# Two-layer network: state-space mixer, pooling mixer and gated expert layers

A Trainium2 kernel in Tile, and a series of changes to it. Each change is traced through the code, then its result is given.

Layer 0 runs `s5` and layer 1 runs `pool_mixer`; each ends in `out_proj`, which adds the projected result to ALPHA times `self.x` and normalises it, and each is followed by `peer`, which routes tokens to experts. The fp32 operands of `proj`, `out_proj` and `vprod` are split by ScalarE and VectorE (or GpSimd) into a high and a low F32R part, and three matmuls accumulate high-high, high-low and low-high in PSUM. Weights stream through the `Weights` class with three `wr`, two `wh` and two `wl` slots, while `out_proj` takes its weights from six rotating `wor` slots into sixteen separately named pairs. In `pool_mixer` a projection loop fills `cp` and `cs`, `windows(g)` computes the pooled values of chunks 2g and 2g + 1, and the closures it returns later write `pH` and `pL`, which a second loop over groups multiplies. Pools are opened and closed as stacks, and the framework derives all semaphores and slot releases from the accesses to each tile.

## The inputs

The reference program's inputs, by name, type and shape:

~~~text
x_prompt: float32 [1, 512, 1024]
x_sample: float32 [8, 8, 1024]
state_s5_re: float32 [8, 64, 64]
state_s5_im: float32 [8, 64, 64]
state_pool: float32 [8, 15, 1024]
state_ssd_conv: float32 [8, 3, 3072]
state_ssd: float32 [8, 32, 64, 128]
s5_w_in: float32 [1024, 1024]
s5_a_re: float32 [64, 64]
s5_a_im: float32 [64, 64]
s5_log_dt: float32 [64]
s5_b_re: float32 [64, 64, 16]
s5_b_im: float32 [64, 64, 16]
s5_c_re: float32 [64, 16, 64]
s5_c_im: float32 [64, 16, 64]
s5_d: float32 [1024]
s5_w_glu: float32 [1024, 1024]
s5_b_glu: float32 [1024]
s5_w_out: float32 [1024, 1024]
pool_w_in: float32 [1024, 1024]
pool_w_grp: float32 [4, 256, 256]
pool_scale: float32 [1024]
pool_w_out: float32 [1024, 1024]
cmlp_w_in: float32 [1024, 2048]
cmlp_b_in: float32 [2048]
cmlp_ln_g: float32 [1024]
cmlp_ln_b: float32 [1024]
cmlp_w_s: float32 [4, 128, 128]
cmlp_b_s: float32 [4, 128]
cmlp_w_out: float32 [1024, 1024]
ssd_w_in: float32 [1024, 5152]
ssd_conv_w: float32 [4, 3072]
ssd_conv_b: float32 [3072]
ssd_dt_bias: float32 [32]
ssd_a_log: float32 [32]
ssd_d: float32 [32]
ssd_norm_g: float32 [2048]
ssd_w_out: float32 [2048, 1024]
ln1_g: float32 [2, 1024]
ln1_b: float32 [2, 1024]
ln2_g: float32 [2, 1024]
ln2_b: float32 [2, 1024]
peer_w_q: float32 [2, 1024, 2048]
peer_keys: float32 [2, 8, 2, 128, 128]
peer_u: float32 [2, 16384, 1024]
peer_v: float32 [2, 16384, 1024]
~~~

## The kernel

This version passes the check below. Parts that the changes do not touch are left out, as marked.

~~~python
from contextlib import ExitStack
import numpy as np
import concourse.bass as bass
import concourse.tile as tile
from concourse import mybir
F32 = mybir.dt.float32
F32R = mybir.dt.float32r
F16 = mybir.dt.float16
I32 = mybir.dt.int32
U32 = mybir.dt.uint32
AF = mybir.ActivationFunctionType
OP = mybir.AluOpType
X = mybir.AxisListType.X
PSUM = bass.MemoryType.PSUM
DRAM = bass.MemoryType.DRAM
D = 1024
KD = 8
SEQ = 512
NB = 8
TS = 64
NT = SEQ + TS
NC = 72
ND = 384
NX = 640
ALPHA = float(4.0 ** 0.25)
EPS = 1e-5
MAGIC = 12582912.0
GS = 16384.0
STEP = -1.0
NG = 12
CR0, CR, GC, PRE = -10.0, (7.5, 7.5), (2.25, 2.25), 1
NPL = 44
XB, WS, WG = 5, (3, 2), 2
VL = (43, 44, 45)
ORDER = [a for a in range(128) if (a + 1) * NPL // 128 > a * NPL // 128]
ORDER += [a for a in range(128) if a not in ORDER]
OFF = [0, 16, 24, 29, 33, 36, 38, 40] + list(range(42, 50))
class Weights:
    def __init__(self, k, pool, srcs):
        self.k, self.pool, self.srcs = k, pool, srcs
        self.raw, self.hl = {}, {}
        self.nl = self.nh = self.ns = self.nu = 0
    def load(self, n):
        while self.nl < min(n, len(self.srcs)):
            src, nk = self.srcs[self.nl][:2]
            t = self.pool.tile([128, KD, 128], F32, name="wr", bufs=3)
            self.k.nc.sync.dma_start(t[:, :nk], src)
            self.raw[self.nl] = t[:, :nk]
            self.nl += 1
    def high(self, n):
        while self.nh < min(n, len(self.srcs)):
            self.load(self.nh + 1)
            nk = self.srcs[self.nh][1]
            h = self.pool.tile([128, KD, 128], F32R, name="wh", bufs=2)
            self.k.nc.scalar.activation(h[:, :nk], self.raw[self.nh], AF.Copy)
            self.hl[self.nh] = [h]
            self.nh += 1
    def split(self, n):
        self.high(n)
        while self.ns < min(n, len(self.srcs)):
            nk = self.srcs[self.ns][1]
            h, l = self.hl[self.ns][0], self.pool.tile([128, KD, 128], F32R, name="wl", bufs=2)
            e = self.k.nc.gpsimd if self.srcs[self.ns][2:] else self.k.nc.vector
            e.tensor_tensor(l[:, :nk], self.raw.pop(self.ns), h[:, :nk].bitcast(F32), op=OP.subtract)
            self.hl[self.ns].append(l)
            self.ns += 1
    def next(self, ahead=1):
        self.split(self.nu + 1)
        self.load(self.nu + 3)
        w = self.hl.pop(self.nu)
        self.nu += 1
        return w
    def next_raw(self):
        if self.nh > self.nu:
            return None
        self.load(self.nu + 3)
        w = self.raw.pop(self.nu)
        self.nu += 1
        self.nh = self.ns = self.nu
        return w
    def ahead(self, low=True):
        self.high(self.nu + 1)
        if low:
            self.split(self.nu + 1)
        self.load(self.nu + 3)
class K:
    def __init__(self, tc, I, O, dbg=None):
        self.tc, self.nc, self.I, self.O, self.dbg = tc, tc.nc, I, O, dbg or {}
        self.st, self.pre = {}, []
    def mm(self, out, lhsT, rhs, start, stop):
        self.nc.tensor.matmul(out, lhsT, rhs, start=start, stop=stop)
    def split(self, h, l, src):
        self.nc.scalar.activation(h, src, AF.Copy)
        self.nc.vector.tensor_tensor(l, src, h.bitcast(F32), op=OP.subtract)
    def pool(self, st, name, **kw):
        kw = dict(bufs=1, side="right", reuse_waits="tile") | kw
        return st.enter_context(self.tc.tile_pool(name=name, **kw))
    def ps(self):
        return self.psa.tile([128, 512], F32, name="pa")
    def psB(self):
        return self.psb.tile([128, 512], F32, name="pb")
    def run(self):
        with ExitStack() as ctx:
# ... lines 104 to 106 left out
            P = lambda name, bufs=1, **kw: ctx.enter_context(tc.tile_pool(name=name, bufs=bufs, **kw))
# ... lines 108 to 112 left out
            srcs = [(I["w_in"][m], KD) for m in range(KD)] + [(I["w_glu"][m], KD) for m in range(KD)]
            for layer in range(2):
                if layer:
                    srcs += [(I["pw_in"][m], KD) for m in range(KD)] + [(I["w_grp"][m], 2) for m in range(KD)]
                srcs += [(I["w_q"][layer, c], KD, "pool") for c in range(16)] + [(I["U"][layer, a], KD) for a in ORDER]
            self.W = Weights(self, wp, srcs)
            self.consts()
            self.pt = self.passthrough()
            for layer in range(2):
                self.s5() if layer == 0 else self.pool_mixer()
                self.peer(layer)
    def consts(self):
        nc, c = self.nc, self.const
        V, G = nc.vector, nc.gpsimd
        it = c.tile([128, 128], I32, name="it")
        G.iota(it, pattern=[[1, 128]], base=0, channel_multiplier=-1)
        self.ident = c.tile([128, 128], F32, name="ident")
        V.tensor_scalar(self.ident, it, 0.0, None, op0=OP.is_equal)
        self.fold = c.tile([128, 128], F32, name="fold")
        V.tensor_scalar(it, it, 63, None, op0=OP.bitwise_and)
        V.tensor_scalar(self.fold, it, 0.0, None, op0=OP.is_equal)
        self.diag = c.tile([128, 16], F32, name="diag")
        V.tensor_scalar(it[:, :16], it[:, :16], 15, None, op0=OP.bitwise_and)
        V.tensor_scalar(self.diag, it[:, :16], 0.0, None, op0=OP.is_equal)
    def route_consts(self, c):
        nc = self.nc
        V, G = nc.vector, nc.gpsimd
        it2 = c.tile([128, 16], I32, name="it2")
        G.iota(it2, pattern=[[1, 16]], base=0, channel_multiplier=0)
        self.off = c.tile([128, 2, 16], F16, name="off")
        for r in range(16):
            G.memset(self.off[:, 0, r:r + 1], float(OFF[r]))
            G.memset(self.off[:, 1, r:r + 1], float(OFF[r] - (OFF[r - 1] if r else 0)))
        self.iota16 = c.tile([128, 16], F16, name="iota16")
        V.tensor_copy(self.iota16, it2)
    def passthrough(self):
        nc, I, O = self.nc, self.I, self.O
        Q = nc.sync
        z = self.zp.tile([128, 512], F32, name="zero")
# ... lines 152 to 164 left out
    def proj(self, outs, w, xh, xl, nk=KD, k0=0, ks=None):
        h, l = w
        for k in ks or range(nk):
            for i, (a, b) in enumerate(((h, xh), (h, xl), (l, xh))):
                for o, sl in outs:
                    self.mm(o, a[:, k, :], b[:, k0 + k, sl], k == 0 and i == 0, k == nk - 1 and i == 2)
    def exp_(self, out, x, p, tag):
        V = self.nc.vector
        n = x.shape[1]
        m, r, q = (p.tile([128, n], F32, name=f"{tag}{i}") for i in range(3))
        ti = p.tile([128, n], I32, name=f"{tag}i")
        yield V.tensor_scalar(r, x, 88.0, -87.0, op0=OP.min, op1=OP.max)
        yield V.tensor_scalar(m, r, 1.4426950408889634, MAGIC, op0=OP.mult, op1=OP.add)
        yield V.tensor_scalar(m, m, MAGIC, None, op0=OP.subtract)
# ... lines 179 to 186 left out
    def sincos(self, sn, cs, ang, p):
        V = self.nc.vector
        n = ang.shape[1]
        m, r, z, s, c = (p.tile([128, n], F32, name=f"sc{i}") for i in range(5))
# ... lines 191 to 198 left out
        for i in range(1, 18):
            f.append(f[-1] * i)
        V.tensor_scalar(s, z, -1.0 / f[15], None, op0=OP.mult)
        yield V.tensor_scalar(c, z, 1.0 / f[16], None, op0=OP.mult)
# ... lines 203 to 211 left out
    def s5(self):
        tc, nc, I, O = self.tc, self.nc, self.I, self.O
        V, G, A, S = nc.vector, nc.gpsimd, nc.scalar, nc.sync
        R0, R1, R2, R3, R4, LB, L0, L1 = (ExitStack() for _ in range(8))
        p0 = self.pool(R0, "s5a")
        p1 = self.pool(R1, "s5b")
        p2 = self.pool(R2, "s5c")
        small = lambda n: p2.tile([128, 64], F32, name=n)
        ldt, lr, li = small("ldt"), small("lr"), small("li")
        A.dma_start(ldt, I["ldt"]); A.dma_start(lr, I["lam_r"]); A.dma_start(li, I["lam_i"])
        b1, b2, c1, c2 = (p2.tile([128, 64, 16], F32, name=k) for k in ("b1", "b2", "c1", "c2"))
        xH = p2.tile([128, KD, NT], F32R, name="x0H"); xL = p2.tile([128, KD, NT], F32R, name="x0L")
        xraw = {}
        def xload(k):
            xraw[k] = p2.tile([128, NT], F32, name="xraw", bufs=XB)
            S.dma_start(xraw[k], I["xT0"][:, k, :])
        xload(0)
        self.W.load(1)
        for k in range(1, XB):
            xload(k)
        PW = p0.tile([128, 9, 2, 64], F32, name="PW")
        CL = p1.tile([128, 64, 9, 16], F32, name="CL")
        BT = LB.enter_context(tc.tile_pool(name="s5t", bufs=1, reuse_waits="tile")).tile([128, 64, 128], F32, name="BT")
        bb = p1.tile([128, 64, 16], F32, name="bb")
        U8 = p1.tile([128, 64, NC], F32, name="U8")
        tg = p2.tile([128, 4, 9, 16], F32, name="tg")
        bc = lambda a: a[:, :, None].to_broadcast([128, a.shape[1], 16])
        def cmul(E, outr, outi, ar, ai, b_r, b_i, t):
            E.tensor_tensor(outr, ar, b_r, op=OP.mult)
            E.tensor_tensor(t, ai, b_i, op=OP.mult)
            E.tensor_tensor(outr, outr, t, op=OP.subtract)
            E.tensor_tensor(outi, ar, b_i, op=OP.mult)
            E.tensor_tensor(t, ai, b_r, op=OP.mult)
            E.tensor_tensor(outi, outi, t, op=OP.add)
        def powered(E, jobs, a, b, last):
            def args(e, w):
                n, k = e.stop - e.start, len(range(9)[w])
                sh = [128, n, k, 16]
                pw = [PW[:, w, r, e].rearrange("p s e -> p e s")[:, :, :, None].to_broadcast(sh) for r in range(2)]
                return pw, [t[:, e, None, :].to_broadcast(sh) for t in (a, b)]
            todo = [(o, t) + args(e, w) for o, t, e, w in jobs]
            for o, t, pw, ab in todo:
                E.tensor_tensor(o, pw[0], ab[0], op=OP.mult)
            for o, t, pw, ab in todo:
                E.tensor_tensor(t, pw[1], ab[1], op=OP.mult)
            for o, t, pw, ab in todo:
                E.tensor_tensor(o, o, t, op=last)
        def params():
# ... lines 260 to 262 left out
            V.tensor_tensor(t1, li, li, op=OP.mult)
            for i, _ in enumerate(self.exp_(dt, ldt, p2, "e")):
                if i == 1:
                    V.tensor_tensor(den, den, t1, op=OP.add)
# ... lines 267 to 271 left out
            V.tensor_tensor(ang, li, dt, op=OP.mult)
            ex = self.exp_(mag, lad, p2, "e")
            for i, _ in enumerate(self.sincos(sn, cs, ang, p2)):
                next(ex, None)
                if i % 3 == 2:
# ... lines 277 to 284 left out
            tmp = p2.tile([128, 4, 8, 16], F32, name="BL", bufs=4).rearrange("p a b c -> p a (b c)")[:, :, :64]
# ... lines 286 to 294 left out
            def taps(E, e0, t):
                e = slice(e0, e0 + 4)
                powered(E, [(CL[:, e], t, e, slice(0, 9))], c1, c2, OP.subtract)
# ... lines 298 to 311 left out
            for h in range(2):
                e = slice(32 * h, 32 * h + 32)
                BL = p2.tile([128, 4, 8, 16], F32, name="BL", bufs=4)
# ... lines 315 to 322 left out
            def turn(q, BL):
                for i in range(2):
                    o = self.psB()
                    for a in range(4):
                        nc.tensor.transpose(o[:, 128 * a:128 * a + 128], BL[i][:, a].rearrange("p s j -> p (s j)"), self.ident)
                    e = 8 * q + 4 * i
                    A.activation(BT[:, e:e + 4, :].rearrange("p a b -> p (a b)"), o, AF.Copy)
            last = None
            for q in range(8):
                BL, tb = ([p2.tile([128, 4, n, 16], F32, name=k, bufs=m)[:, :, :8] for _ in range(2)] for k, n, m in (("BL", 8, 4), ("tb", 9, 2)))
# ... lines 333 to 340 left out
            for e0 in range(4 * NG, 64, 4):
                taps(V, e0, p2.tile([128, 4, 9, 16], F32, name="tb", bufs=2))
                yield
        par = params()
        for k in range(KD):
            self.split(xH[:, k, :], xL[:, k, :], xraw[k])
            if k + XB < KD:
                xload(k + XB)
            if k == 1:
                self.W.load(2)
            if k == 4:
                for t, n in ((b1, "b1"), (b2, "b2"), (c1, "c1"), (c2, "c2")):
                    S.dma_start(t, I[n])
            if k == 0:
                self.W.split(1)
            next(par)
        du = self.dram.tile([D, NT], F32, name="du")
        duv = du.rearrange("(g j) (s c) -> s j g c", j=16, s=8)
        for m in range(KD):
            w = self.W.next()
            o = [self.ps(), self.ps()]
            self.proj([(o[q][:, :288], slice(288 * q, 288 * q + 288)) for q in range(2)], w, xH, xL)
            self.W.ahead()
            uT = p2.tile([128, NT], F32, name="xraw", bufs=XB)
            for q in range(2):
                A.activation(uT[:, 288 * q:288 * q + 288], o[q][:, :288], AF.Copy)
            A.dma_start(du[128 * m:128 * m + 128, :], uT)
            for _ in range(3):
                next(par, None)
# ... lines 370 to 375 left out
        R2.close()
        p2 = self.pool(R2, "s5d")
        HS = p2.tile([128, 73, 2, 32], F32, name="HS")
        SS = p2.tile([128, 8, 2, 32], F32, name="SS")
        S.dma_start(HS[:, :8].rearrange("p a b c -> p (a b c)"), I["h0"])
        G.memset(HS[:, 8], 0.0)
        dk = p2.tile([128, 32], F32, name="dk"); dm = p2.tile([128, 32, 16], F32, name="dm")
# ... lines 383 to 385 left out
        Tb = [p3.tile([128, 16, 128], F32, name=f"T{q}") for q in range(3)]
        for q in range(3):
            G.memset(Tb[q], 0.0)
        def toeplitz(q):
            BR = p3.tile([128, 2, 8, 4, 16], F32, name="BR")
# ... lines 391 to 393 left out
            KT = p3.tile([128, 8, 128], F32, name="KT", bufs=2)
# ... lines 395 to 417 left out
        H2 = self.pool(R4, "s5h").tile([128, 73, 2, 32], F32, name="H2")
        AP = p2.tile([128, 8, 2, 2, 32], F32, name="AP")
        tap = p2.tile([128, 4, 32], F32, name="tap")
# ... lines 421 to 431 left out
        def swap(sl):
            for ri in range(2):
                for par in range(2):
                    d, s = H2[64 * ri:64 * ri + 64, sl, par], HS[64 * par:64 * par + 64, sl, ri]
                    if ri == par:
                        A.activation(d, s, AF.Copy)
                    else:
                        S.dma_start(d, s)
        def steps(jobs):
            ws = []
            for dst, h, si, a1, a2 in jobs:
                n = h.shape[1]
                hr = h[:, :, ::-1, :]
                w1, w2 = (p2.tile([128, 8, 2, 32], F32, name=k, bufs=2) for k in ("w1", "w2"))
                ws.append((w1[:, :n], w2[:, :n]))
                V.tensor_tensor(w1[:, :n], a1[:, None].to_broadcast([128, n, 2, 32]), h, op=OP.mult)
                V.tensor_tensor(w2[:, :n], a2[:, None].to_broadcast([128, n, 2, 32]), hr, op=OP.mult)
# ... lines 449 to 455 left out
        H = HS[:, 9:].rearrange("p (b r) k g -> p b r k g", r=8)
# ... lines 457 to 461 left out
        for q in range(0, 7, 2):
            qs = range(q, min(q + 2, 7))
            steps([(H[:, 1:, i], H[:, :7, 7], H[:, 1:, i], AP[:, i, 0], AP[:, i, 1]) for i in qs])
            for i in qs:
                swaps.append(lambda i=i: swap(slice(9 + i, 73, 8)))
        dy = self.dram.tile([D, 8, NC], F32, name="dy")
        gp_ = L0.enter_context(tc.tile_pool(name="s5g", bufs=1, reuse_waits="tile"))
        gg = gp_.tile([128, KD, NT], F32, name="gg")
        bgl = gp_.tile([128, KD], F32, name="bgl")
        HF = gp_.tile([128, 9, 2, 32], F32, name="HF")
        S.dma_start(bgl, I["s5_b_glu"])
        yT = {}
        def yload(m, p, n=2):
            yT[m] = p.tile([128, NT], F32, name="yT", bufs=n)
            S.dma_start(yT[m], dy[128 * m:128 * m + 128].rearrange("d t c -> d (t c)"))
        def gelu(m):
            A.activation(gg[:, m, :], yT.pop(m), AF.Gelu_apprx_tanh)
# ... lines 479 to 495 left out
        for g0 in range(0, 64, 8):
# ... lines 497 to 507 left out
            if g0 % 16 == 8:
                gs = slice(g0 - 8, g0 + 8)
                for m in range(max(0, g0 // 8 - 3), min(g0 // 8 - 1, 4)):
                    yload(m, gp_)
                    if m < 2:
# ... lines 513 to 517 left out
        per = self.per = self.ctx.enter_context(tc.tile_pool(name="per", bufs=1, side="right", reuse_waits="tile"))
        self.x = per.tile([128, 5, D], F32, name="x")
        self.xH = per.tile([128, KD, NX], F32R, name="xH")
        self.xL = per.tile([128, KD, NX], F32R, name="xL")
        oH, oL = self.xH, self.xL
        pw = self.pool(R0, "s5w")
        p5 = L1.enter_context(tc.tile_pool(name="s5f", bufs=1, reuse_waits="tile"))
        gH = p5.tile([128, KD, NT], F32R, name="gH"); gL = p5.tile([128, KD, NT], F32R, name="gL")
        for m in range(KD):
# ... lines 527 to 529 left out
            if m >= 2:
                gelu(m)
            self.split(gH[:, m], gL[:, m], gg[:, m, :])
            if m == 1:
                self.W.split(self.W.nu + 2)
        self.route_consts(per)
        def states():
            hf = HF.rearrange("p a r g -> p (a r) g")
            for a0, n in ((0, 2), (2, 4), (6, 4), (10, 4), (14, 4)):
                o = self.psB()
                for a in range(n):
                    nc.tensor.transpose(o[:32, 128 * a:128 * a + 128], hf[:, a0 + a, :], self.ident)
                hT = p5.tile([32, 4, 128], F32, name="hT", bufs=2)
                A.activation(hT[:, :n, :].rearrange("p a b -> p (a b)"), o[:32, :128 * n], AF.Copy)
                for a in range(n):
                    nm = "s5_re" if a % 2 == 0 else "s5_im"
                    dst = O[nm + "_p"][0] if a0 == 0 else O[nm + "_s"][(a0 + a - 2) // 2]
                    G.dma_start(dst.rearrange("(g r) p -> g (r p)", r=2), hT[:, a, :])
                yield
        def gate(m, o):
            s_ = p5.tile([128, 8, NC], F32, name="sg", bufs=2)
            for q in range(2):
                A.activation(s_[:, 4 * q:4 * q + 4, :].rearrange("p a b -> p (a b)"), o[q][:, :288], AF.Sigmoid, bias=bgl[:, m:m + 1])
            og = p5.tile([128, NC, 8], F32, name="og", bufs=2)
            V.tensor_tensor(og.rearrange("p c s -> p s c"), gg[:, m, :].rearrange("p (s c) -> p s c", s=8), s_, op=OP.mult)
            ogf = og.rearrange("p c s -> p (c s)")
            self.split(oH[:, m, :SEQ], oL[:, m, :SEQ], ogf[:, TS:])
            self.split(oH[:, m, SEQ:].rearrange("p (r t) -> p r t", r=2), oL[:, m, SEQ:].rearrange("p (r t) -> p r t", r=2),
                       ogf[:, None, :TS].to_broadcast([128, 2, TS]))
        last = None
        for m in range(KD):
# ... lines 561 to 576 left out
            if m == 1:
                S.dma_start(self.x, I["x0"])
                self.out_load(I["w_out"], 0, pw)
                fin = states()
            if m > 1:
                next(fin, None)
            if m == 6:
                self.out_split(WS[0], pw)
        gate(*last)
        L1.close()
        L0.close()
        self.out_proj(0)
        R0.close()
    def out_load(self, wsrc, layer, p):
        def part(i):
            t = p.tile([128, 512], F32, name="wor", bufs=6)
            self.nc.sync.dma_start(t, wsrc[i // KD, i % KD])
            return t
        parts = [part(i) for i in range(6)]
        ln = self.ln_load("ln1", layer, *(p.tile([128, D], F32, name=n) for n in ("gain", "bias")))
        self.wo = part, parts, ln, {}, p
    def out_split(self, n, p):
        part, parts, ln, hl, _ = self.wo
        while len(hl) < min(n, 16):
            i = len(hl)
            h = p.tile([128, 512], F32R, name=f"woh{i}")
            l = p.tile([128, 512], F32R, name=f"wol{i}")
            self.split(h, l, parts[i])
            hl[i] = (h, l)
            if len(parts) < 16:
                parts.append(part(len(parts)))
    def out_proj(self, layer):
        nc, I = self.nc, self.I
        oH, oL = self.xH, self.xL
        st = ExitStack()
        p = self.pool(st, f"wo{layer}")
        part, parts, ln, hl, _ = self.wo
        def res(tt):
            for half in range(2):
                o = self.ps()
                for k in range(KD):
                    self.out_split(8 * half + k + 3, p)
                    h, l = hl[8 * half + k]
                    a, b = oH[:, k, 128 * tt:128 * tt + 128], oL[:, k, 128 * tt:128 * tt + 128]
                    self.mm(o, a, h, k == 0, False)
                    self.mm(o, a, l, False, False)
                    self.mm(o, b, h, False, k == KD - 1)
                xs = self.x[:, tt, 512 * half:512 * half + 512]
                yield nc.vector.scalar_tensor_tensor(xs, xs, ALPHA, o, op0=OP.mult, op1=OP.add)
                yield self.stats(tt, half, p)
        self.norms(res, ln, p, lambda tt: None, True, False)
        if f"x1_{layer}" in self.dbg:
            nc.sync.dma_start(self.dbg[f"x1_{layer}"], self.x)
        st.close()
    def ln_load(self, name, layer, gain, bias):
        nc, I = self.nc, self.I
        nc.sync.dma_start(gain, I[name + "_g"][layer:layer + 1, :].to_broadcast([128, D]))
        nc.sync.dma_start(bias, I[name + "_b"][layer:layer + 1, :].to_broadcast([128, D]))
        return gain, bias
    def stats(self, tt, half, p):
        if half == 0:
            self.st[tt] = p.tile([128, 2, 6], F32, name=f"st{tt}")
        self.nc.vector.bn_stats(self.st[tt][:, half, :], self.x[:, tt, 512 * half:512 * half + 512])
    def layer_norm(self, tt, ln, p):
        V = self.nc.vector
        x = self.x[:, tt, :]
        v = p.tile([128, 5], F32, name="rs", bufs=2)
        ve, y, t, mv = v[:, 0:1], v[:, 1:2], v[:, 2:3], v[:, 3:5]
        yield V.bn_aggr(mv, self.st.pop(tt))
        yield V.tensor_scalar(ve, mv[:, 1:2], EPS, -0.5, op0=OP.add, op1=OP.mult)
        yi = y.bitcast(I32)
        yield V.scalar_tensor_tensor(x, x, mv[:, 0:1], ln[0], op0=OP.subtract, op1=OP.mult)
        yield V.tensor_scalar(yi, ve.bitcast(I32), 1, None, op0=OP.arith_shift_right)
        yield V.tensor_scalar(yi, yi, -1, 0x1ef759df, op0=OP.mult, op1=OP.add)
        for _ in range(3):
            yield V.scalar_tensor_tensor(t, y, ve, y, op0=OP.mult, op1=OP.mult)
            yield V.scalar_tensor_tensor(y, t, 1.5, y, op0=OP.add, op1=OP.mult)
        yield V.scalar_tensor_tensor(x, x, y, ln[1], op0=OP.mult, op1=OP.add)
    def early(self):
        w, o = self.W.next(), self.ps()
        self.proj([(o[:, :ND], slice(0, ND))], w, self.xH, self.xL)
        self.pre.append((w, o))
        if len(self.pre) == 1:
            self.W.ahead()
    def projected(self, n):
        if self.pre:
            w, o = self.pre.pop(0)
            outs = [(self.ps()[:, :NT - ND], slice(ND, NT))]
            self.proj(outs, w, self.xH, self.xL)
            outs.insert(0, (o[:, :ND], slice(0, ND)))
        else:
            outs = [(self.ps()[:, :b - a], slice(a, b)) for a, b in ((0, n), (n, NT))]
            self.proj(outs, self.W.next(), self.xH, self.xL)
        return outs
    def norms(self, res, ln, p, then, transposed, beside):
        run = {}
        def rest(tt):
            yield from self.layer_norm(tt, ln, p)
            then(tt)
            if transposed:
                yield from self.transpose_x(tt)
        for _ in res(0):
            pass
        for tt in range(5):
# ... lines 681 to 691 left out
            for _ in c:
                pass
            if transposed and tt > 2:
                self.early()
            run[tt] = a
        for _ in run[4]:
            pass
    def transpose_x(self, tt):
        cols = slice(128 * tt, 128 * tt + 128)
        q = []
        for k0 in (0, 4):
            q.append(self.psB())
            for k in range(4):
                self.nc.tensor.transpose(q[-1][:, 128 * k:128 * k + 128], self.x[:, tt, 128 * (k0 + k):128 * (k0 + k) + 128], self.ident)
            self.nc.scalar.activation(self.xH[:, k0:k0 + 4, cols], q[-1].rearrange("p (k t) -> p k t", k=4), AF.Copy)
        yield
        for k0, o in zip((0, 4), q):
            h = self.xH[:, k0:k0 + 4, cols]
            yield self.nc.vector.tensor_tensor(self.xL[:, k0:k0 + 4, cols], o.rearrange("p (k t) -> p k t", k=4), h.bitcast(F32), op=OP.subtract)
    def pool_mixer(self):
        tc, nc, I, O = self.tc, self.nc, self.I, self.O
        V, G, A, S = nc.vector, nc.gpsimd, nc.scalar, nc.sync
        st, st2 = ExitStack(), ExitStack()
        po_ = self.pool(st, "pmo")
        oH, oL = self.xH, self.xL
        sc = po_.tile([128, KD], F32, name="sc")
        S.dma_start(sc, I["pool_scale"])
        p = self.pool(st2, "pm")
        cp = p.tile([128, KD, 16 + SEQ], F32, name="cp")
        cs = p.tile([128, KD, NB, 24], F32, name="cs")
        sp = p.tile([128, KD, NB, 15], F32, name="sp")
        ci = p.tile([128, 16], I32, name="ci")
        G.iota(ci, pattern=[[1, 16]], base=1, channel_multiplier=0)
        S.dma_start(sp, I["pool_st"])
        S.dma_start(O["pool_s"][:, 0:7, :], I["state_pool"][:, 8:15, :])
        G.memset(cp[:, :, :16], 0.0)
        G.memset(cs[:, :, :, 0:1], 0.0)
        G.tensor_copy(cs[:, :, :, 1:16], sp)
        cf = p.tile([128, 16], F32, name="cf")
        rc = p.tile([128, 4, 16], F32, name="rc")
        V.tensor_copy(cf, ci)
        for g in range(4):
            V.tensor_scalar(rc[:, g, :], cf, float(2 << g), None, op0=OP.min)
        V.reciprocal(rc, rc)
        pH = p.tile([128, KD, NT], F32R, name="pH"); pL = p.tile([128, KD, NT], F32R, name="pL")
        def windows(g):
            ms, out = slice(2 * g, 2 * g + 2), []
            for buf, n, dst0 in ((cp, SEQ, 0), (cs, 8, SEQ)):
                sh = [128, 2, 16 + SEQ] if buf is cp else [128, 2, NB, 24]
                src, cut = buf[:, ms], lambda t, a, b: t[:, :, a:b] if buf is cp else t[:, :, :, a:b]
                cur = src
                for j in range(g + 1):
                    d = 1 << j
                    lo = 16 - ((2 << g) - (2 << j))
                    nx = p.tile(sh, F32, name=f"win{dst0}", bufs=2)
                    V.tensor_tensor(cut(nx, lo, 16 + n), cut(cur, lo, 16 + n), cut(cur, lo - d, 16 + n - d), op=OP.add)
                    cur = nx
                po = p.tile([128, 2, n] if buf is cp else [128, 2, NB, n], F32, name=f"po{dst0}", bufs=2)
                V.scalar_tensor_tensor(po, cut(cur, 16, 16 + n), 1.0 / (2 << g), cut(src, 16, 16 + n), op0=OP.mult, op1=OP.subtract)
                if buf is cp:
                    t = p.tile([128, 2, 16], F32, name="po16", bufs=2)
                    V.tensor_tensor(t, cur[:, :, 16:32], rc[:, g:g + 1, :].to_broadcast([128, 2, 16]), op=OP.mult)
                    V.tensor_tensor(po[:, :, :16], t, src[:, :, 16:32], op=OP.subtract)
                else:
                    po = po.rearrange("p m b t -> p m (b t)")
                w_ = n if buf is cp else TS
                sp_ = pH[:, ms, dst0:dst0 + w_], pL[:, ms, dst0:dst0 + w_], po
                out.append(lambda sp_=sp_: self.split(*sp_))
            return out
        late = []
        for m in range(KD):
            outs = self.projected(ND)
# ... lines 764 to 767 left out
            A.activation(cs[:, m, :, 16:], b[:, SEQ - ND:].rearrange("p (b t) -> p b t", b=NB), AF.Copy)
            for f in late:
                f()
            late = windows(m // 2) if m % 2 and m < 7 else []
        def rows():
            for sample, n in ((False, 16), (True, TS)):
                row = p.tile([TS, D], F32, name="row", bufs=1)
                for h in range(2):
                    o = self.ps()
                    for a in range(4):
                        m = 4 * h + a
                        t = cp[:, m, SEQ:]
                        if sample:
                            t = p.tile([128, TS], F32, name="rt", bufs=2)
                            G.tensor_copy(t.rearrange("p (b t) -> p b t", b=NB), cs[:, m, :, 16:])
                        nc.tensor.transpose(o[:n, 128 * a:128 * a + 128], t, self.ident)
                    A.activation(row[:n, 512 * h:512 * h + 512], o[:n, :], AF.Copy)
                if not sample:
                    S.dma_start(O["pool_p"][0], row[1:16, :])
                else:
                    for b in range(NB):
                        S.dma_start(O["pool_s"][b, 7:15, :], row[8 * b:8 * b + 8, :])
        self.out_load(I["pw_out"], 1, po_)
        for m in range(KD):
            if m == WG:
                late = windows(3)
            if m == 5:
                for f in late:
                    f()
            if m == 6:
                rows()
                self.out_split(WS[1], po_)
            w = self.W.next()
            o = [self.ps(), self.ps()]
            self.proj([(o[0], slice(0, SEQ)), (o[1][:, :TS], slice(SEQ, NT))], w, pH, pL, nk=2, k0=2 * (m // 2))
            self.W.ahead()
            s_ = sc[:, m:m + 1]
            A.activation(oH[:, m, :SEQ], o[0], AF.Copy, scale=s_)
            V.scalar_tensor_tensor(oL[:, m, :SEQ], o[0], s_, oH[:, m, :SEQ].bitcast(F32), op0=OP.mult, op1=OP.subtract)
            o2 = o[1][:, None, :TS].to_broadcast([128, 2, TS])
            h2, l2 = (t[:, m, SEQ:].rearrange("p (r t) -> p r t", r=2) for t in (oH, oL))
            A.activation(h2, o2, AF.Copy, scale=s_)
# ... lines 810 to 813 left out
    def peer(self, layer):
        tc, nc, I = self.tc, self.nc, self.I
        V, G, A, S = nc.vector, nc.gpsimd, nc.scalar, nc.sync
        st, rt, rk, rq, ct = (ExitStack() for _ in range(5))
        pg = self.pool(st, "pg")
        gidx = pg.tile([128, 2, 128], I32, name="gidx")
        ggate = pg.tile([128, 2, 128], F32, name="ggate")
        acc = pg.tile([128, 2, D], F32, name="acc")
        gs = self.gather(layer, pg, gidx, ggate, acc)
        GD = self.dram.tile([10, 128, 128, 32], F32, name=f"GD{layer}")
        SD = self.dram.tile([128, 128, ND], F32, name=f"SD{layer}")
        p2 = self.pool(rt, "pr2")
        xT = p2.tile([128, KD, ND], F32, name="xT")
        G.tensor_tensor(xT, self.xH[:, :, :ND].bitcast(F32), self.xL[:, :, :ND].bitcast(F32), op=OP.add)
        pr = self.pool(rk, "pr")
        it = pr.tile([128, 128], I32, name="it")
        G.iota(it, pattern=[[1, 128]], base=0, channel_multiplier=0)
        self.iota8 = p2.tile([128, 128, 8], F16, name="iota8")
        A.activation(self.iota8, it[:, :, None].to_broadcast([128, 128, 8]), AF.Copy)
        tv = pr.tile([128, 5, 16, 16], F32, name="tv")
        ti = pr.tile([128, 5, 16, 16], U32, name="ti")
# ... lines 835 to 837 left out
        def kload(q):
            kraw[q] = pq.tile([128, 4, 128], F32, name="kraw", bufs=2)
            S.dma_start(kraw[q], I["keysT"][layer][:, 4 * q:4 * q + 4])
        def ksplit(q):
            h = pq.tile([128, 4, 128], F32R, name="kH", bufs=2); l = pq.tile([128, 4, 128], F32R, name="kL", bufs=2)
            self.split(h, l, kraw[q])
            khl[q] = (h, l)
        kload(0)
        kload(1)
        def scores(c, qH, qL):
            o = [self.psB(), self.psB()]
            kH, kL = khl[c // 4]
            sc = pq.tile([128, 5, 128], F32, name="sc", bufs=3)
            for tt in range(5):
                ts = slice(128 * tt, 128 * tt + 128)
                d = o[tt // 4][:, 128 * (tt % 4):128 * (tt % 4) + 128]
                for i, (a, b) in enumerate(((qH, kH), (qH, kL), (qL, kH))):
                    self.mm(d, a[:, ts], b[:, c % 4, :], i == 0, i == 2)
            A.activation(sc[:, :4].rearrange("p a b -> p (a b)"), o[0], AF.Copy)
            A.activation(sc[:, 4], o[1][:, :128], AF.Copy)
            return sc
        def tops(c, sc):
            self.top16([(sc[:, tt], tv[:, tt, c], ti[:, tt, c]) for tt in range(5)])
        prev = prev2 = None
        for c in range(16):
            outs = self.projected(NT // 2)
            self.W.ahead()
            if c % 4 == 0:
                ksplit(c // 4)
                if c // 4 + 2 < 4:
                    kload(c // 4 + 2)
            if layer == 0:
                next(self.pt, None)
            if prev:
                s_ = (c - 1, scores(c - 1, *prev))
            qH = pq.tile([128, NX], F32R, name="qH", bufs=2); qL = pq.tile([128, NX], F32R, name="qL", bufs=2)
            for o, cols in outs:
                n = min(SEQ, cols.stop) - cols.start
                self.split(qH[:, cols.start:cols.start + n], qL[:, cols.start:cols.start + n], o[:, :n])
                if cols.stop > SEQ:
                    self.split(*(t[:, SEQ:].rearrange("p (r t) -> p r t", r=2) for t in (qH, qL)),
                               o[:, None, n:].to_broadcast([128, 2, TS]))
            if prev2:
                tops(*prev2)
# ... lines 882 to 887 left out
        LG = ExitStack()
        NA, pv, pe2 = 4, [], []
        kept, Gt, vraw = {}, {}, {}
        def gtile(a):
            if a // NA not in Gt:
                t = pe2[0].tile([128, 10, NA, 32], F32, name="Gt", bufs=2)
                a0 = a // NA * NA
                S.dma_start(t.rearrange("p k a t -> p k (a t)"), GD[:, :, a0:a0 + NA, :].rearrange("k b a t -> b k (a t)"))
                Gt[a // NA] = t
            return Gt[a // NA][:, :, a % NA, :]
        def vload(n):
            if n < 128 and n not in vraw:
                t = pv[0].tile([128, D], F32, name="vr", bufs=3)
                S.dma_start(t, I[f"peer_v{layer}"][128 * n:128 * n + 128, :])
                vraw[n] = t
                if n > 2:
                    gtile(n)
        def begin():
            pv.append(self.pool(LG, "pv", side="left"))
            return pv[0]
        def ending(i):
            if i in VL:
                vload(VL.index(i))
# ... lines 911 to 915 left out
        def spill():
            n, o = last
            g = p2.tile([128, ND], F32, name="g", bufs=3)
            A.activation(g, o[:, :ND], AF.Gelu_apprx_tanh)
            A.dma_start(SD[ORDER[n]], g)
# ... lines 921 to 960 left out
        def gload(n):
            if n < 128 and seq[n][0] == "s" and seq[n][1] not in sraw:
                g = pe2[0].tile([128, ND], F32, name="gs", bufs=2)
                S.dma_start(g, SD[seq[n][1]])
                sraw[seq[n][1]] = g
        def vsplit(n):
            if n < 128 and n not in vhl:
                h = pe.tile([128, D], F32R, name="vh", bufs=2)
                l = pe.tile([128, D], F32R, name="vl", bufs=2)
                self.split(h, l, vraw[n])
                vhl[n] = (h, l)
        def sstep():
            w = self.W.next()
            o = self.psB()
            self.proj([(o[:, :ND], slice(0, ND))], w, self.xH, self.xL)
            self.W.ahead()
            g = pe.tile([128, ND], F32, name="g", bufs=PRE + 1)
            A.activation(g, o[:, :ND], AF.Gelu_apprx_tanh)
            return g
        def weights(n, g):
            a = seq[n][1]
            v = g.rearrange("p (k t) -> p k t", k=12)
            V.tensor_tensor(v[:, :10], v[:, :10], gtile(a), op=OP.mult)
            for k in (10, 11):
                V.tensor_tensor(v[:, k], v[:, k], kept[k][:, a], op=OP.mult)
            wh = pe2[0].tile([128, ND], F32R, name="wwh", bufs=2); wl = pe2[0].tile([128, ND], F32R, name="wwl", bufs=2)
            self.split(wh, wl, g)
            return wh, wl
        def vprod(n, w):
            wh, wl = w
            h, l = vhl.pop(n)
            for tt in range(3):
                ts = slice(128 * tt, 128 * tt + 128)
                for i, (a, b) in enumerate(((wh, h), (wh, l), (wl, h))):
                    for q in range(2):
                        self.mm(ab[2 * tt + q], a[:, ts], b[:, 512 * q:512 * q + 512], n == 0 and i == 0, n == 127 and i == 2)
# ... lines 997 to 1023 left out
        ln = self.ln_load("ln2", layer, *(pv[0].tile([128, D], F32, name="vr", bufs=3) for _ in range(2)))
        def ffn(tt):
            for h in range(2):
                xs = self.x[:, tt, 512 * h:512 * h + 512]
                if tt < 3:
                    o = ab[2 * tt + h]
                elif tt == 3:
                    o = acc[:, 0, 512 * h:512 * h + 512]
                else:
                    o = self.ps()
                    self.mm(o, self.fold, acc[:, 1, 512 * h:512 * h + 512], True, True)
                yield V.scalar_tensor_tensor(xs, xs, ALPHA, o, op0=OP.mult, op1=OP.add)
                yield self.stats(tt, h, pe)
# ... lines 1037 to 1042 left out
    def top16(self, sets):
        V = self.nc.vector
        for s, v, i in sets:
            V.max(v[:, 0:8], s)
        for s, v, i in sets:
            V.max_index(i[:, 0:8], v[:, 0:8], s)
        for s, v, i in sets:
            V.match_replace(s, v[:, 0:8], s, -3.0e38)
        for s, v, i in sets:
            V.max(v[:, 8:16], s)
        for s, v, i in sets:
            V.max_index(i[:, 8:16], v[:, 8:16], s)
    def routing(self, tv, ti, p, rk, gidx, ggate, GD, kept, begin, ending):
        nc = self.nc
        V, A, S = nc.vector, nc.scalar, nc.sync
        i1T = p.tile([128, ND], F16, name="i1T"); i2T = p.tile([128, ND], F16, name="i2T")
        gH = p.tile([128, ND], F16, name="gH"); gL = p.tile([128, ND], F16, name="gL")
# ... lines 1060 to 1062 left out
        for u in range(2):
            yield from self.stage2(tv[:, 3 + u:4 + u], ti[:, 3 + u:4 + u], 1, p2, r)
            f = p2.tile([128, 128], F32, name="idf")
# ... lines 1066 to 1094 left out
        def hots(i):
            ts = slice(8 * i, 8 * i + 8)
            bcs = lambda t: t[:, None, ts].to_broadcast(sh)
            Bm = ph.tile(sh, F16, name="Bm", bufs=2); Am = ph.tile(sh, F16, name="Am", bufs=1)
            AH = ph.tile(sh, F16, name="AH", bufs=2); AL = ph.tile(sh, F16, name="AL", bufs=2)
            V.tensor_tensor(Bm, self.iota8, bcs(i2T), op=OP.is_equal)
            V.tensor_tensor(Am, self.iota8, bcs(i1T), op=OP.is_equal)
            V.tensor_tensor(AH, Am, bcs(gH), op=OP.mult)
            V.tensor_tensor(AL, Am, bcs(gL), op=OP.mult)
            return Bm, AH, AL
        prev = None
        for i in range(49):
            new = hots(i) if i < 48 else None
            if i:
                if (i - 1) % 4 == 0:
                    stg = pl.tile([128, 128, 32], F32, name="stg", bufs=2)
# ... lines 1111 to 1128 left out
    def stage2(self, tv, ti, nt, p, out):
        nc = self.nc
        V, A = nc.vector, nc.scalar
        n8 = 8 * nt
        T = lambda n, w, dt=F32: p.tile([128, 8, w], dt, name=n)[:, :n8]
        v = tv.rearrange("p t (h s) k -> p (t h) s k", s=2)
        ids = p.tile([128, 8, 2, 16], F16, name="ids")[:, :n8]
# ... lines 1136 to 1154 left out
        rep, hot, prod = (p.tile([128, 8, 16, 16], F16, name=k)[:, :n8] for k in ("rep", "hot", "prod"))
        def total(t, o):
            n = 16
            while n > 2:
                n //= 2
                V.tensor_tensor(t[:, :, :, :n], t[:, :, :, :n], t[:, :, :, n:2 * n], op=OP.add)
                yield 0.6 * nt * n / 8
            V.tensor_tensor(o, t[:, :, :, 0], t[:, :, :, 1], op=OP.add)
# ... lines 1163 to 1188 left out
    def gather(self, layer, p, gidx, ggate, acc):
        nc, I = self.nc, self.I
        V, A = nc.vector, nc.scalar
        act = p.tile([128, 2, 128], F32, name="gact")
        def rows(table, u, j):
            t = p.tile([128, D], F32, name="grow", bufs=6)
            nc.gpsimd.indirect_dma_start(out=t, out_offset=None, in_=table,
                                         in_offset=bass.IndirectOffsetOnAxis(ap=gidx[:, u, j:j + 1], axis=0))
            return t
# ... lines 1198 to 1214 left out
def prep(inputs):
    a = {k: np.asarray(v) for k, v in inputs.items()}
    C = np.ascontiguousarray
    X = np.concatenate([a["x_prompt"][0], a["x_sample"].reshape(TS, D)], 0)
# ... lines 1219 to 1251 left out
OUTS = {
# ... lines 1253 to 1256 left out
def kernel(**inputs):
# ... lines 1258 to 1261 left out
    I = {n: nc.dram_tensor("in_" + n, v.shape, mybir.dt.from_np(v.dtype), kind="ExternalInput").ap() for n, v in arrays.items()}
    O = {n: nc.dram_tensor("out_" + n, v, F32, kind="ExternalOutput").ap() for n, v in OUTS.items()}
# ... lines 1264 to 1271 left out
~~~

## The check

Each version is built for the chip and then run in the instruction-level simulator with its race detector on. The run must end, and the outputs must be finite and agree with the reference within bounds. A version can fail by a data race (a PSUM bank conflict among them), a semaphore race, a deadlock, NaN or inf, wrong values, a read of memory that it has not written, or a refusal by the build. The simulator fills memory that was never written with NaN and refuses most reads of bytes that still belong to an earlier tile. Tile gives a tile its slot at its first write; tiles of one tag take their slots in the order in which the code first writes them, while other ready work may be reordered; a deadlock over slots is found when the kernel is built.

## Change 1, to the kernel above

~~~diff
--- before.py
+++ after.py
@@ -30,7 +30,7 @@
 NG = 12
 CR0, CR, GC, PRE = -10.0, (7.5, 7.5), (2.25, 2.25), 1
 NPL = 44
-XB, WS, WG = 5, (3, 2), 2
+XB, WS = 5, (3, 2)
 VL = (43, 44, 45)
 ORDER = [a for a in range(128) if (a + 1) * NPL // 128 > a * NPL // 128]
 ORDER += [a for a in range(128) if a not in ORDER]
@@ -720,15 +720,15 @@
         cp = p.tile([128, KD, 16 + SEQ], F32, name="cp")
         cs = p.tile([128, KD, NB, 24], F32, name="cs")
         sp = p.tile([128, KD, NB, 15], F32, name="sp")
-        ci = p.tile([128, 16], I32, name="ci")
-        G.iota(ci, pattern=[[1, 16]], base=1, channel_multiplier=0)
         S.dma_start(sp, I["pool_st"])
         S.dma_start(O["pool_s"][:, 0:7, :], I["state_pool"][:, 8:15, :])
         G.memset(cp[:, :, :16], 0.0)
         G.memset(cs[:, :, :, 0:1], 0.0)
         G.tensor_copy(cs[:, :, :, 1:16], sp)
+        ci = p.tile([128, 16], I32, name="ci")
         cf = p.tile([128, 16], F32, name="cf")
         rc = p.tile([128, 4, 16], F32, name="rc")
+        G.iota(ci, pattern=[[1, 16]], base=1, channel_multiplier=0)
         V.tensor_copy(cf, ci)
         for g in range(4):
             V.tensor_scalar(rc[:, g, :], cf, float(2 << g), None, op0=OP.min)
@@ -768,7 +768,7 @@
             A.activation(cs[:, m, :, 16:], b[:, SEQ - ND:].rearrange("p (b t) -> p b t", b=NB), AF.Copy)
             for f in late:
                 f()
-            late = windows(m // 2) if m % 2 and m < 7 else []
+            late = windows(m // 2) if m % 2 else []
         def rows():
             for sample, n in ((False, 16), (True, TS)):
                 row = p.tile([TS, D], F32, name="row", bufs=1)
@@ -789,8 +789,6 @@
                         S.dma_start(O["pool_s"][b, 7:15, :], row[8 * b:8 * b + 8, :])
         self.out_load(I["pw_out"], 1, po_)
         for m in range(KD):
-            if m == WG:
-                late = windows(3)
             if m == 5:
                 for f in late:
                     f()
~~~

The change calls windows(3) at the end of the projection loop instead of at m == WG in the group loop, drops WG, and moves the ci tile and its iota lower. Two things are to be checked: whether the late list from windows(3) survives to m == 5 and fills pH and pL chunks 6 and 7 before proj reads them, and whether ci is written before cf copies it.

`late = windows(m // 2) if m % 2 else []` gives windows(0), windows(1) and windows(2) at m of 1, 3 and 5, and `for f in late:` runs each list one iteration later. At m of 7 an empty list is run, then late becomes windows(3), below the copy into `cs[:, m, :, 16:]`. `out_load` and the definition of `rows` follow and do not assign late.

The group loop runs the list once, under `if m == 5:`. Its two splits write chunks 6 and 7 of pH and pL, columns 0 to 511 and 512 to 575. With `k0=2 * (m // 2)` those chunks are read only at m of 6 and 7, below the writes. The po0 tile of windows(3) takes the slot of windows(1), whose split ran at m of 4.

`G.iota(ci, ...)` now stands directly above `V.tensor_copy(cf, ci)` and fills all 16 columns. It stands below the copy of sp into cs, which waits for nothing written further down. The copy into cf therefore reads written data.

Verdict: it passes the check.

Result: the version passed the check.

## Change 2, to the kernel above

~~~diff
--- before.py
+++ after.py
@@ -580,8 +580,6 @@
                 fin = states()
             if m > 1:
                 next(fin, None)
-            if m == 6:
-                self.out_split(WS[0], pw)
         gate(*last)
         L1.close()
         L0.close()
~~~

The change removes the early out_split(WS[0], pw) call at m == 6 of the s5 gate loop, so out_proj(0) makes every woh and wol tile itself. Two things are to be checked: whether out_split inside res fills each hl entry before the matmuls read it, and whether the wo0 pool, now holding all sixteen pairs, fits in SBUF beside per and s5w.

`out_load` hands over an empty dictionary, and `norms` first drains `res(0)`. There `self.out_split(8 * half + k + 3, p)` stands above `h, l = hl[8 * half + k]`. The first call makes entries 0 to 2, each later call adds one until, at half 1, k 5, the count is 8 + 5 + 3 = 16. The count always exceeds the index read. Six parts are loaded beforehand and each of the first ten splits appends the next, so parts holds min(6 + i, 16) items when index i is split.

A woh or wol tile is 512 x 4 bytes, 2 KiB per partition, so sixteen pairs take 64 KiB. s5w keeps six wor tiles, gain and bias, 20 KiB; per keeps x, xH and xL, 60 KiB. In the kernel above, three pairs lay in s5w and thirteen in wo0. `R0.close()`, which ends s5w, stands below `self.out_proj(0)`, so both pools are open together: 32 + 52 KiB there, 20 + 64 KiB here, 84 KiB both ways, with the small statistics tiles of wo0 unchanged. The tiles fit in the same space.

Verdict: it passes the check.

Result: the version passed the check.

## Change 3, on top of change 1

~~~diff
--- before.py
+++ after.py
@@ -794,7 +794,6 @@
                     f()
             if m == 6:
                 rows()
-                self.out_split(WS[1], po_)
             w = self.W.next()
             o = [self.ps(), self.ps()]
             self.proj([(o[0], slice(0, SEQ)), (o[1][:, :TS], slice(SEQ, NT))], w, pH, pL, nk=2, k0=2 * (m // 2))
~~~

The change removes the out_split(WS[1], po_) call after rows() in the pool mixer, leaving all splits of pw_out to out_proj(1). Two things are to be checked: whether the six wor slots are freed by splits in the order in which part refills them, and whether every hl entry is written by out_split before res multiplies by it.

`out_load` issues part(0) to part(5), which fill the six wor slots. `out_split` takes `i = len(hl)`, so it splits parts 0, 1, 2 and on in this order; each split reads its part once on ScalarE and once on VectorE. Below the split, `parts.append(part(len(parts)))` loads index 6 + i, whose slot is that of index i. The load waits for the two readers of part i, which stand above it and wait for part i's load and for accessors of earlier tiles in the woh and wol bytes, all further up. The woh and wol tiles have sixteen names each, so no split waits for a matmul of `res` to free a slot. Ten refills, at i of 0 to 9, bring the list to sixteen, and no circle forms.

hl is empty when `out_proj(1)` begins. In `res(0)`, `self.out_split(8 * half + k + 3, p)` precedes the read of `hl[8 * half + k]`: three entries exist before entry 0 is read, and all sixteen from half 1, k 5 on. For tt of 1 to 4 the while loop does nothing. Every matmul reads a pair that is written above it.

Verdict: it passes the check.

Result: the version passed the check.

## Change 4, on top of change 3

~~~diff
--- before.py
+++ after.py
@@ -30,7 +30,7 @@
 NG = 12
 CR0, CR, GC, PRE = -10.0, (7.5, 7.5), (2.25, 2.25), 1
 NPL = 44
-XB, WS = 5, (3, 2)
+XB = 5
 VL = (43, 44, 45)
 ORDER = [a for a in range(128) if (a + 1) * NPL // 128 > a * NPL // 128]
 ORDER += [a for a in range(128) if a not in ORDER]
@@ -580,8 +580,6 @@
                 fin = states()
             if m > 1:
                 next(fin, None)
-            if m == 6:
-                self.out_split(WS[0], pw)
         gate(*last)
         L1.close()
         L0.close()
@@ -592,30 +590,29 @@
             t = p.tile([128, 512], F32, name="wor", bufs=6)
             self.nc.sync.dma_start(t, wsrc[i // KD, i % KD])
             return t
-        parts = [part(i) for i in range(6)]
-        ln = self.ln_load("ln1", layer, *(p.tile([128, D], F32, name=n) for n in ("gain", "bias")))
-        self.wo = part, parts, ln, {}, p
-    def out_split(self, n, p):
-        part, parts, ln, hl, _ = self.wo
-        while len(hl) < min(n, 16):
-            i = len(hl)
-            h = p.tile([128, 512], F32R, name=f"woh{i}")
-            l = p.tile([128, 512], F32R, name=f"wol{i}")
-            self.split(h, l, parts[i])
-            hl[i] = (h, l)
-            if len(parts) < 16:
-                parts.append(part(len(parts)))
+        self.wo = part, [part(i) for i in range(6)], self.ln_load("ln1", layer, *(p.tile([128, D], F32, name=n) for n in ("gain", "bias")))
     def out_proj(self, layer):
         nc, I = self.nc, self.I
         oH, oL = self.xH, self.xL
         st = ExitStack()
         p = self.pool(st, f"wo{layer}")
-        part, parts, ln, hl, _ = self.wo
+        part, parts, ln = self.wo
+        hl = {}
+        def sp(i):
+            while len(hl) < min(i + 1, 16):
+                n = len(hl)
+                h = p.tile([128, 512], F32R, name=f"woh{n}")
+                l = p.tile([128, 512], F32R, name=f"wol{n}")
+                self.split(h, l, parts[n])
+                hl[n] = (h, l)
+                if len(parts) < 16:
+                    parts.append(part(len(parts)))
+        sp(3)
         def res(tt):
             for half in range(2):
                 o = self.ps()
                 for k in range(KD):
-                    self.out_split(8 * half + k + 3, p)
+                    sp(8 * half + k + 2)
                     h, l = hl[8 * half + k]
                     a, b = oH[:, k, 128 * tt:128 * tt + 128], oL[:, k, 128 * tt:128 * tt + 128]
                     self.mm(o, a, h, k == 0, False)
@@ -771,7 +768,7 @@
             late = windows(m // 2) if m % 2 else []
         def rows():
             for sample, n in ((False, 16), (True, TS)):
-                row = p.tile([TS, D], F32, name="row", bufs=1)
+                row = p.tile([TS, D], F32, name="row", bufs=2)
                 for h in range(2):
                     o = self.ps()
                     for a in range(4):
~~~

The change replaces out_split with a local sp inside out_proj, drops the early split in s5, shortens self.wo to three items, and gives row two buffers. Two things are to be checked: whether sp(3) and sp(8 * half + k + 2) fill each hl entry before its matmuls, and whether the pm pool with a second row slot fits in SBUF.

`sp(3)` runs while `len(hl) < min(4, 16)`, so entries 0 to 3 are split before `norms` is called. In `res`, `sp(8 * half + k + 2)` leaves at least min(8 * half + k + 3, 16) entries: at half 0 it adds nothing at k of 0 and 1 and entry 4 at k of 2, and reaches sixteen at half 1, k 5. The index read is 8 * half + k, always below the count. `self.wo` is built with three items and unpacked into three, and split n, for n of 0 to 9, is followed by the refill with index 6 + n, so parts[n] is present.

A row tile is 1024 x 4 bytes, so the second slot adds 4 KiB to pm. The kernel as printed kept two pairs, four tiles of 2 KiB, in pmo through `self.out_split(WS[1], po_)`, and pmo is open beside pm. The version it starts from no longer has that call, so 8 KiB of pmo are free and 4 KiB are taken: the two pools together stay 4 KiB below the printed kernel. The three early pairs of s5w move to wo0, which is open at the same time, so that sum is unchanged.

Verdict: it passes the check.

Result: the version passed the check.

## Change 5, on top of change 1

~~~diff
--- before.py
+++ after.py
@@ -580,8 +580,6 @@
                 fin = states()
             if m > 1:
                 next(fin, None)
-            if m == 6:
-                self.out_split(WS[0], pw)
         gate(*last)
         L1.close()
         L0.close()
~~~

The change removes the early out_split(WS[0], pw) call from the s5 gate loop and keeps the out_split(WS[1], po_) call in the pool mixer. Two things are to be checked: whether out_proj(0), starting from an empty hl, splits each weight before its matmul, and whether the wo0 tiles take only bytes whose earlier tiles have been released.

`self.wo` for layer 0 carries `{}`, and no line now fills it before `out_proj(0)`. In `res(0)`, `self.out_split(8 * half + k + 3, p)` creates entries 0, 1 and 2 ahead of the first read and one more per step, up to sixteen at half 1, k 5. `hl[8 * half + k]` is therefore split above its three matmuls. The six preloaded parts, plus one refill after each of the first ten splits, keep parts[i] available. Layer 1 calls `out_load` again and gets a fresh dictionary for `self.out_split(WS[1], po_)`.

wo0 is opened inside `out_proj`, below `L1.close()` and `L0.close()`, while s5w stays open until `R0.close()`. The 32 weight tiles of wo0 have 32 names, so each takes a slot once, at its first write. The pool is made with `reuse_waits="tile"`, and a release depends on every accessor of the old tile; those accessors all stand above `self.out_proj(0)`. s5w gives up three pairs, 12 KiB, and wo0 gains them, so the weight, gain and bias tiles of the two still span 84 KiB together. The first writes find their bytes released.

Verdict: it passes the check.

Result: the version passed the check.

## Change 6, on top of change 2

~~~diff
--- before.py
+++ after.py
@@ -30,7 +30,7 @@
 NG = 12
 CR0, CR, GC, PRE = -10.0, (7.5, 7.5), (2.25, 2.25), 1
 NPL = 44
-XB, WS, WG = 5, (3, 2), 2
+XB = 5
 VL = (43, 44, 45)
 ORDER = [a for a in range(128) if (a + 1) * NPL // 128 > a * NPL // 128]
 ORDER += [a for a in range(128) if a not in ORDER]
@@ -590,30 +590,29 @@
             t = p.tile([128, 512], F32, name="wor", bufs=6)
             self.nc.sync.dma_start(t, wsrc[i // KD, i % KD])
             return t
-        parts = [part(i) for i in range(6)]
-        ln = self.ln_load("ln1", layer, *(p.tile([128, D], F32, name=n) for n in ("gain", "bias")))
-        self.wo = part, parts, ln, {}, p
-    def out_split(self, n, p):
-        part, parts, ln, hl, _ = self.wo
-        while len(hl) < min(n, 16):
-            i = len(hl)
-            h = p.tile([128, 512], F32R, name=f"woh{i}")
-            l = p.tile([128, 512], F32R, name=f"wol{i}")
-            self.split(h, l, parts[i])
-            hl[i] = (h, l)
-            if len(parts) < 16:
-                parts.append(part(len(parts)))
+        self.wo = part, [part(i) for i in range(6)], self.ln_load("ln1", layer, *(p.tile([128, D], F32, name=n) for n in ("gain", "bias")))
     def out_proj(self, layer):
         nc, I = self.nc, self.I
         oH, oL = self.xH, self.xL
         st = ExitStack()
         p = self.pool(st, f"wo{layer}")
-        part, parts, ln, hl, _ = self.wo
+        part, parts, ln = self.wo
+        hl = {}
+        def sp(i):
+            while len(hl) < min(i + 1, 16):
+                n = len(hl)
+                h = p.tile([128, 512], F32R, name=f"woh{n}")
+                l = p.tile([128, 512], F32R, name=f"wol{n}")
+                self.split(h, l, parts[n])
+                hl[n] = (h, l)
+                if len(parts) < 16:
+                    parts.append(part(len(parts)))
+        sp(3)
         def res(tt):
             for half in range(2):
                 o = self.ps()
                 for k in range(KD):
-                    self.out_split(8 * half + k + 3, p)
+                    sp(8 * half + k + 2)
                     h, l = hl[8 * half + k]
                     a, b = oH[:, k, 128 * tt:128 * tt + 128], oL[:, k, 128 * tt:128 * tt + 128]
                     self.mm(o, a, h, k == 0, False)
@@ -718,15 +717,15 @@
         cp = p.tile([128, KD, 16 + SEQ], F32, name="cp")
         cs = p.tile([128, KD, NB, 24], F32, name="cs")
         sp = p.tile([128, KD, NB, 15], F32, name="sp")
-        ci = p.tile([128, 16], I32, name="ci")
-        G.iota(ci, pattern=[[1, 16]], base=1, channel_multiplier=0)
         S.dma_start(sp, I["pool_st"])
         S.dma_start(O["pool_s"][:, 0:7, :], I["state_pool"][:, 8:15, :])
         G.memset(cp[:, :, :16], 0.0)
         G.memset(cs[:, :, :, 0:1], 0.0)
         G.tensor_copy(cs[:, :, :, 1:16], sp)
+        ci = p.tile([128, 16], I32, name="ci")
         cf = p.tile([128, 16], F32, name="cf")
         rc = p.tile([128, 4, 16], F32, name="rc")
+        G.iota(ci, pattern=[[1, 16]], base=1, channel_multiplier=0)
         V.tensor_copy(cf, ci)
         for g in range(4):
             V.tensor_scalar(rc[:, g, :], cf, float(2 << g), None, op0=OP.min)
@@ -787,14 +786,11 @@
                         S.dma_start(O["pool_s"][b, 7:15, :], row[8 * b:8 * b + 8, :])
         self.out_load(I["pw_out"], 1, po_)
         for m in range(KD):
-            if m == WG:
-                late = windows(3)
             if m == 5:
                 for f in late:
                     f()
             if m == 6:
                 rows()
-                self.out_split(WS[1], po_)
             w = self.W.next()
             o = [self.ps(), self.ps()]
             self.proj([(o[0], slice(0, SEQ)), (o[1][:, :TS], slice(SEQ, NT))], w, pH, pL, nk=2, k0=2 * (m // 2))
~~~

The change moves weight splitting into a local sp in out_proj, moves the ci iota, and removes WS, WG, the windows(3) call at m == WG and the out_split call after rows(). Two things are to be checked: whether sp fills each hl entry before its matmul, and whether pH and pL chunks 6 and 7 are written before proj reads them at m of 6 and 7.

`sp(3)` makes entries 0 to 3 before `norms` is called, and `sp(8 * half + k + 2)` leaves at least min(8 * half + k + 3, 16) entries above each read of `hl[8 * half + k]`. The weights are in place. The iota stands directly above `V.tensor_copy(cf, ci)`, so ci is written too.

pH and pL are filled by the splits that `windows(g)` returns, chunks 2g and 2g + 1. The projection loop keeps `late = windows(m // 2) if m % 2 and m < 7 else []`: m of 1, 3 and 5 give g of 0, 1 and 2, and at m of 7 `m < 7` is false, so late ends as an empty list. The call `late = windows(3)` stood under `if m == WG:`, and those lines are gone. At `if m == 5:` the loop over late runs zero times.

At m of 6, k0 is 6, and proj takes the pair (h, xh) first, so it reads `pH[:, 6, 0:512]` before any pL. pH owns its slot since the split of windows(0), but chunk 6 was never written and its bytes are an earlier tile's leftovers. The read is refused; on a chip, garbage would enter oH.

Verdict: it reads memory that it has not written, or goes out of bounds.

Result: the version read memory that it had not written, or went out of bounds.

~~~text
RuntimeError: Attempt to read data for sbuf tensor pH_16545 (id: 2263) accessed memory that's potentially conflicting with
  - Gt_15906 (line 887, 
~~~
